# A change to a kernel

A Trainium2 kernel in raw Bass. Each change is traced through the code before it is run; then its result is given, and at the end why.

## The inputs

From the reference program:

~~~python
D_MODEL = 1024
BATCH = 1
SEQ = 1024
DEPTH = 2
N_MIXERS = 2
PLE_DIM = 256
CONV_DIM = D_MODEL
CONV_WIDTH = 31
HEAD_DIM = 64
HEADS_PER_GROUP = 8
DILATION_GROUPS = ((128, 1), (512, 4), (2048, 16))
N_GROUPS = len(DILATION_GROUPS)
QKV_DIM = N_GROUPS * HEADS_PER_GROUP * HEAD_DIM
ATTN_OUT_DIM = HEADS_PER_GROUP * HEAD_DIM
BLOCK = 128
ROPE_THETA = 500000.0
ROT_DIM = HEAD_DIM // 4
EPS = 1e-6
NEG_INF = -1e30
N_CONV_LAYERS = (DEPTH + 1) // 2
N_ATTN_LAYERS = DEPTH // 2
OUT_SCALE = (2.0 * DEPTH) ** -0.5
PLE_SCALE = 0.5
DEPTH_2 = 1
GRID_W = 64
NA_HEADS = 8
NA_HEAD_DIM = 64
NA_WIDTH = NA_HEADS * NA_HEAD_DIM
NA_ROWS = 8
NA_COLS = 16
RET_HEADS = 4
RET_QK_DIM = 64
RET_V_DIM = 2 * RET_QK_DIM
RET_QK_WIDTH = RET_HEADS * RET_QK_DIM
RET_V_WIDTH = RET_HEADS * RET_V_DIM
RET_CHUNK = 128
ROPE_BASE = 10000.0
MIX_WIDTH = NA_WIDTH + RET_V_WIDTH
IN_WIDTH = 3 * NA_WIDTH + 2 * RET_QK_WIDTH + 2 * RET_V_WIDTH
D_FF = 4 * D_MODEL
NEG = -1e30
F32 = jnp.float32
def setup_inputs(seed=0):
    out = dict(first_inputs(seed))
    for name, value in second_inputs(seed + 1).items():
        if name != "x":
            out[name + "_2"] = value
    return out
def setup_inputs(seed=0):
    import zlib
    import numpy as np
    out = dict(_drawn_inputs(seed))
    spreads = {}
    factors = {'norm_g': 8.0,
     'conv_dw_b': 6.37,
     'conv_ln_g': 8.0,
     'conv_ln_b': 8.0,
     'attn_q_norm': 8.0,
     'attn_k_norm': 8.0,
     'ple_norm_g': 64.0,
     'na_rpb_2': 200.0,
     'ret_norm_gain_2': 51.17,
     'norm_mix_2': 10.303,
     'norm_mlp_2': 51.744,
     'norm_final_2': 19.182}
    for name, (base, spread) in spreads.items():
        noise = np.random.default_rng([zlib.crc32(name.encode()), seed]).standard_normal(out[name].shape)
        drawn = base * np.exp(spread * noise) if base else spread * noise
        out[name] = __import__('jax').numpy.asarray(drawn.astype(out[name].dtype))
    for name, factor in factors.items():
        out[name] = (out[name] * factor).astype(out[name].dtype)
    return out
~~~

## The kernel

This version passes the check below. Parts that the changes do not touch are left out, as marked.

~~~python
from collections import defaultdict
from contextlib import ExitStack, contextmanager
import concourse.bass as bass
from concourse import mybir
F32 = mybir.dt.float32
F32R = mybir.dt.float32r
I32 = mybir.dt.int32
ALU = mybir.AluOpType
ACT = mybir.ActivationFunctionType
AX = mybir.AxisListType
P = 128
D = 1024
T = 1024
KT = D // P
HALF = 512
PLE_K = 2
# ... lines 17 to 22 stand in the diff
GRID_W = 64
NA_ROWS = 8
RET_HEADS = 4
FF_CHUNKS = 4
EPS = 1e-6
NEG = -1e30
SCALE = HD**-0.5
ROUND = 12582912.0
PI = 3.1415925
INV_TWO_PI = 0.15915494309189535
# ... lines 33 to 36 left out
POOL_TAPS = 11
# ... lines 38 to 40 left out
W_TILES = {"conv_in": 24, "conv_out": 8, "ple0": 8, "attn": PAIRS * 10, "attn_out": 4, "ple1": 8,
           "na": PAIRS * 3, "ret": 12, "mix_out": 8, "mlp": 64}
# ... lines 43 to 57 left out
class Tally:
# ... lines 59 to 63 left out
    def now(self, name, back=0):
        at = self.base[name] - back
        for i, per in self.loops:
            at = i * per.get(name, 0) + at
        return at
    def next(self, name, n=1):
        self.base[name] += n
        return self.now(name)
    @contextmanager
    def loop(self, eng, count, **per):
        start = dict(self.base)
        with eng.Fori(0, count) as i:
            self.loops.append((i, per))
            yield i
            self.loops.pop()
        found = {k: v - start.get(k, 0) for k, v in self.base.items() if v != start.get(k, 0)}
        assert found == per, f"one pass raises {found}"
        for k, v in per.items():
            self.base[k] = start.get(k, 0) + count * v
class Region:
    def __init__(self, nc, *spans):
        self.nc, self.spans = nc, [list(s) for s in spans]
    def take(self, name, shape, dt=F32):
        n = 4
        for x in shape[1:]:
            n *= x
        for span in self.spans:
            if span[1] - span[0] >= n:
                at = span[0]
                span[0] += -(-n // 32) * 32
                self.at = at
                return self.nc.alloc_sbuf_tensor_at(name, shape, dt, offset=at)
        raise ValueError(f"no room for {name}")
def build(nc, x, p, positions, vecs, dw, w, wp, rpb, decay, masks, na_masks, rot, mats, diffs, stats_dram, out,
          stop=99):
    with ExitStack() as ctx:
# ... lines 100 to 104 left out
        S = Semaphores()
# ... lines 106 to 108 left out
        KB = 1024
        X0, HA0, HB0, W0, M0 = base, base + 32 * KB, base + 96 * KB, base + 160 * KB, base + 184 * KB
# ... lines 111 to 124 left out
        ones = rm.take("ones", [P, P])
        ident = rm.take("ident", [P, P])
        head_ones = rm.take("head_ones", [P, P])
        perm = rm.take("perm", [P, P])
# ... lines 129 to 135 left out
        def col(name, k=0, n=1):
            return vec[:, VEC[name] + k:VEC[name] + k + n]
        def dcol(name, k):
            return vec[:, bass.ds(k + VEC[name], 1)]
        rc = Region(nc, (X0, HA0))
# ... lines 141 to 149 left out
        ry = Region(nc, (HB0, W0))
        Y = ry.take("Y", [P, KT, T])
        G = ry.take("G", [P, KT, T])
        def side(tag, at):
            a = Region(nc, (at + 28 * KB, at + 32 * KB)).take(f"p_{tag}0", [P, T])
            b = Region(nc, (at + 60 * KB, at + 64 * KB)).take(f"p_{tag}1", [P, T])
            return a, b
        ra = Region(nc, (HB0, W0), (free0, end))
        y_at = ra.take("y_at", [P, PAIRS, T])
        qT, kT, vT, q_in, k_in, cosT, sinT = (
# ... lines 160 to 165 stand in the diff
        st_x = ra.take("st_x", [P, GROUPS, GROUPS, BLOCKS, 2, 2])
        cw = ra.take("cw", [P, 3, GROUPS * GROUPS * BLOCKS * 2])
        q_root = ra.take("q_root", [P, T])
        at_q = Region(nc, (ra.at, ra.at + 4 * KB))
        sc = [at_q.take(f"sc{i}", [P, 2, 2 * P]) for i in range(2)]
# ... lines 171 to 178 stand in the diff
        nqT, nkT, nvT = (rmix.take(n, [P, T]) for n in ("nqT", "nkT", "nvT"))
        nV = rmix.take("nV", [P, BLOCKS, P])
        na_mask = rmix.take("na_mask", [P, NA_ALL + NA_INNER, GRID_W])
        bias = [rmix.take(f"bias{h}", [P, NA_ALL + NA_INNER, GRID_W]) for h in range(2)]
        nO = rmix.take("nO", [P, BLOCKS, 2, HD])
# ... lines 184 to 187 left out
        rr = Region(nc, (HA0 + 32 * KB, HB0), (free0, end))
# ... lines 189 to 193 left out
        d_neg = Region(nc, (rr.at, rr.at + 8 * KB)).take("d_neg", [P, SPAN])
# ... lines 195 to 198 left out
        p_a, p_b = side("A", HA0), side("B", HB0)
        AB = [ctx.enter_context(nc.psum_tensor(f"ps_{n}", [P, T], F32)) for n in "AB"]
        CD = [ctx.enter_context(nc.psum_tensor(f"ps_{n}", [P, T], F32)) for n in "CD"]
# ... lines 202 to 204 left out
        def attn_keys(g, b):
            own = (b, 1, P if g < 2 else 2 * P)
# ... lines 207 to 214 left out
        def stats_moves(tile, own, g):
            tile = tile.rearrange("p b h s -> p b (h s)")
            d = stats_dram[g]
            if own == 0:
                return [(tile, d.rearrange("(b p) s -> p b s", p=P))]
            if own == 1:
                return [(tile[:, c::2, :], d[c * HALF:(c + 1) * HALF].rearrange("(p r) s -> p r s", r=4))
                        for c in range(2)]
            d = d.rearrange("(i b r) s -> r i b s", b=BLOCKS, r=2)
            return [(tile[c * HD:(c + 1) * HD], d[c]) for c in range(2)]
        @block.sync
        def _(sp):
            n = Tally()
            def weight_pair(t):
                for q in range(2):
                    sp.wait_ge(S[f"w_ready{q}"], n.now(f"w_ready{q}"))
# ... lines 231 to 235 left out
            sp.dma_start(ones[:, :], mats[0]).then_inc(S["ones_loaded"], 16)
# ... lines 237 to 240 left out
            sp.dma_start(ident[:, :], mats[1]).then_inc(S["ident_loaded"], 16)
            sp.dma_start(head_ones[:, :], mats[2]).then_inc(S["head_ones_loaded"], 16)
            sp.dma_start(perm[:, :], mats[3]).then_inc(S["perm_loaded"], 16)
            with n.loop(sp, N_USE // 2 - 1, w_ready0=1, w_ready1=1) as i:
                weight_pair(i * 2 + 2)
            if stop == 2:
# ... lines 247 to 249 left out
                sp.wait_ge(S["stored"], 16 * PAIRS)
# ... lines 251 to 269 left out
        def _(pool):
# ... lines 271 to 273 left out
            def split_lo(q):
                pool.wait_ge(S["w_rounded"], n.next("w_rounded"))
                pool.tensor_tensor(w_lo[q][:, :, :], w_raw[q][:, :, :], w_hi[q][:, :, :].bitcast(F32),
                                   ALU.subtract).then_inc(S[f"w_ready{q}"], 1)
# ... lines 278 to 285 left out
            def add_taps(u, part, first=False):
                for j in range(ADD_ENDS[part], ADD_ENDS[part + 1]):
                    if j == 0:
                        pool.wait_ge(S["tap_product"], n.next("tap_product"))
                        if not first:
                            pool.wait_ge(S["y_ready"], n.now("y_ready"))
                            n.next("y_ready")
                    pool.wait_ge(S["tap_product"], n.next("tap_product"))
                    if j > 0:
                        pool.wait_ge(S["pool_tap"], n.now("pool_tap"))
                    pool.tensor_tensor(accp[u][:, :], (tap_out[0] if j == 0 else accp[u])[:, :],
                                       tap_out[(j + 1) % 2][:, :], ALU.add).then_inc(S["pool_tap"], 1)
# ... lines 298 to 313 left out
            for k in range(KT):
                pool.wait_ge(S["z_hi"], k + 1)
                pool.tensor_tensor(HA[1][:, k, :], Y[:, k, :], HA[0][:, k, :].bitcast(F32),
                                   ALU.subtract).then_inc(S["z_ready"], 1)
# ... lines 318 to 320 left out
            with n.loop(pool, (N_USE - W_TILES["conv_in"]) // 2 - 1, w_loaded0=16, w_loaded1=16, lin_done0=1,
                        lin_done1=1, w_rounded=2):
# ... lines 323 to 325 left out
            for i, k in enumerate(POOL_OUT):
                pool.wait_ge(S["out_gained"], i + 1)
                pool.tensor_tensor(X[:, k, :], X[:, k, :], rstd[:, :], ALU.mult).then_inc(S["pool_out_ready"], 1)
        @block.tensor
        def _(pe):
            n = Tally()
            def take_ab():
                b = n.ab
                n.ab ^= 1
                pe.wait_ge(S[f"ab_free{b}"], n.now(f"ab_free{b}"))
                n.next(f"ab_free{b}")
                return b
            def take_cd():
                b = n.cd
                n.cd ^= 1
                pe.wait_ge(S[f"cd_free{b}"], n.now(f"cd_free{b}"))
                n.next(f"cd_free{b}")
                return b
# ... lines 344 to 362 left out
            def column_sums(src, m, b, first=True, last=True):
                for c in range(2):
                    cols = slice(c * HALF, (c + 1) * HALF)
                    op = pe.matmul(CD[b][:, cols], m[:, :], src[:, cols], start=first, stop=last)
                return op
            def norm_stats():
                pe.wait_ge(S["ssum_added"], n.next("ssum_added", KT))
                column_sums(ssum, ones, take_cd()).then_inc(S["stats_done"], 1)
# ... lines 371 to 391 left out
            for k in range(KT):
                pe.wait_ge(S["y_sq_ready"], k + 1)
                column_sums((sq, ta)[k % 2], ones, b, k == 0, k == KT - 1).then_inc(S["y_sq_used"], 1)
# ... lines 395 to 427 left out
            def scores(u, keys, q, k):
# ... lines 429 to 436 left out
                op.then_inc(S["scores_done"], 1)
# ... lines 438 to 442 left out
            def values(u, b, keys, t, v):
                h, bq = UNITS[u]
                k0, nk = keys(bq)
                pe.wait_ge(S["turned_copied"], n.next("turned_copied"))
# ... lines 447 to 450 left out
            def attention(keys, q, k, v_t, s, t, v):
                slots = {}
                for u in range(len(UNITS) + 2):
# ... lines 454 to 457 left out
                    if 1 <= u <= len(UNITS):
                        pe.wait_ge(S["probs_ready"], n.next("probs_ready"))
# ... lines 460 to 464 left out
            def dilated(g):
                slots = {}
                for u in range(BLOCKS + 2):
                    if u < BLOCKS:
                        k0, nk, _ = attn_keys(g, u)
                        b = take_ab()
                        for h in range(2):
                            rows = slice(HD * h, HD * h + HD)
                            op = pe.matmul(AB[b][:, h * HALF:h * HALF + nk * P], qT[rows, u * P:(u + 1) * P],
                                           kT[rows, k0 * P:(k0 + nk) * P], start=True, stop=True)
                        op.then_inc(S["scores_done"], 1)
                    if u == 1:
                        turn(lambda c: vT[:, c * P:(c + 1) * P], BLOCKS)[1].then_inc(S["v_turned"], 1)
                    if 1 <= u <= BLOCKS:
                        pe.wait_ge(S["probs_ready"], n.next("probs_ready"))
# ... lines 480 to 482 left out
                    if u >= 2:
                        k0, nk, _ = attn_keys(g, u - 2)
                        pe.wait_ge(S["turned_copied"], n.next("turned_copied"))
                        for h in range(2):
                            for c in range(nk):
                                at = (h * nk + c) * P
                                op = pe.matmul(CD[slots[u - 2]][:, T - P + HD * h:T - P + HD * h + HD],
# ... lines 490 to 511 stand in the diff
                b = take_cd()
                for c in range(2):
                    half = CD[b][:, c * HALF:(c + 1) * HALF]
                    todo = [(0, 4 * c + i, half[:, i * P:(i + 1) * P], ident[:, :]) for i in range(4)]
                    todo += [(1, 2 * r + c, half.rearrange("p (t r) -> p r t", r=4)[:, r, :], ident[:, :])
                             for r in range(4)]
                    todo += [(2, r // 2, half.rearrange("p (t r) -> p r t", r=16)[:, r, :],
                              ident[:, (r % 2) * HD + c * 32:(r % 2) * HD + c * 32 + 32]) for r in range(16)]
                    for i, (g, blk, dst, sel) in enumerate(todo):
                        op = pe.matmul(dst, O[:, g, blk, :], sel, start=(i == 0), stop=(i == len(todo) - 1),
                                       skip_group_check=True)
                op.then_inc(S["combined"], 1)
            def pair(last):
                for g in range(GROUPS):
                    if g > 0:
                        qkv(g % 2, g)
                    pe.wait_ge(S["qk_ready"], n.next("qk_ready"))
                    dilated(g)
                linear(1, HA)
                if not last:
                    qkv(0, 0)
                combine()
# ... lines 534 to 541 stand in the diff
            if stop < 3:
                return
            def ys_ready(k):
                pe.wait_ge(S["ys_ready"], k + 1)
            def out_half(t, half, pre=None):
                if half == 0:
                    pe.wait_ge(S[f"w_ready{t}"], n.next(f"w_ready{t}"))
                b = take_ab()
                for k in range(PAIRS):
                    if pre:
                        pre(k)
                    op = products(b, t, YS, [k], w0=half * PAIRS, first=(k == 0), last=(k == PAIRS - 1))
# ... lines 554 to 566 left out
            with n.loop(pe, PAIRS // 2, w_ready0=3, w_ready1=3, ab_free0=19, ab_free1=19, cd_free0=18, cd_free1=18,
                        probs_ready=32, turned_copied=32, nO_scaled=2):
# ... lines 569 to 571 left out
                        .then_inc(S["combined"], 1)
                for t in range(2):
                    linear(t, HB)
                    linear(t ^ 1, HB)
                    if t == 1:
                        turn_out()
# ... lines 578 to 584 stand in the diff
                    pe.wait_ge(S[f"ab_free{b}"], n.now(f"ab_free{b}"))
                bq = linear(0, HB)
                bk = linear(1, HB)
                evacuated(bq)
                column_sums(rqT, perm, take_cd()).then_inc(S["rq_swapped"], 1)
                evacuated(bk)
                column_sums(rkT, perm, take_cd()).then_inc(S["rk_swapped"], 1)
# ... lines 592 to 596 left out
                v_copied = n.now(f"cd_free{turned}")
                pe.wait_ge(S["rqk_ready"], n.next("rqk_ready"))
                for h in range(2):
                    rows = slice(HD * h, HD * h + HD)
                    slots = []
                    for jt in range(BLOCKS + 1):
# ... lines 603 to 610 left out
                        if jt == 1:
                            pe.wait_ge(S[f"cd_free{turned}"], v_copied)
# ... lines 613 to 622 left out
                    pe.wait_ge(S[f"cd_free{out_b}"], n.now(f"cd_free{out_b}"))
                    column_sums(r_m1, ones, take_cd()).then_inc(S["r_sum"], 1)
# ... lines 625 to 631 left out
                    column_sums(r_root, ones, take_cd()).then_inc(S["r_var"], 1)
# ... lines 633 to 659 left out
        def _(act):
# ... lines 661 to 664 left out
            def after(name):
                act.wait_ge(S[name], n.next(name))
# ... lines 667 to 674 left out
            def next_cd():
                b = n.cd
                n.cd ^= 1
                n.next(f"cd_free{b}")
                return b, S[f"cd_free{b}"]
            def inverse_root(dst, b, scale, done):
                act.activation(dst, CD[b][:, :], ACT.Ln, scale=scale, bias=eps[:, :]).then_inc(S[f"cd_free{b}"], 1)
                act.wait_ge(S[f"cd_free{b}"], n.now(f"cd_free{b}"))
                act.activation(dst, dst, ACT.Exp, scale=-0.5).then_inc(S[done], 1)
# ... lines 684 to 687 left out
            def absorb(gain, hi, xs):
                settle()
                act.activation(hi, xs, ACT.Identity, scale=gain).then_inc(S["hi_ready"], 1)
                act.wait_ge(S["ssum_added"], n.now("ssum_added"))
# ... lines 692 to 711 left out
            def tap_products(u, c, part):
                if part == 0:
                    act.wait_ge(S["glu_ready"], n.next("glu_ready"))
                    act.wait_ge(S["tap_product"], n.now("tap_product"))
# ... lines 716 to 719 left out
                for j in range(TAP_ENDS[part], TAP_ENDS[part + 1]):
                    at = CONV_W - POOL_TAPS + j
                    if j != 1:
                        sums = 0 if j == 0 else max(j - 2, 1)
                        act.wait_ge(S["pool_tap"], n.now("pool_tap") + sums)
                    act.activation(tap_out[j % 2][:, :], ypad[u][:, at:at + T], ACT.Identity,
                                   scale=act_dw[:, at:at + 1]).then_inc(S["tap_product"], 1)
# ... lines 727 to 751 left out
            with n.loop(act, KT // 2 - 1, ab_free0=3, ab_free1=3, w_loaded0=48, w_loaded1=48, lin_done0=3,
                        lin_done1=3, glu_ready=2, act_dw_ready=2, pool_tap=2 * (POOL_TAPS - 1),
# ... lines 754 to 765 left out
            act.activation(ssum[:, :], CD[b][:, :], ACT.Identity, scale=1.0 / D).then_inc(free, 1)
# ... lines 767 to 774 left out
            for k in range(KT + 1):
                if k < KT:
                    after("ln_scaled")
                    act.activation(Y[:, k, :], Y[:, k, :], ACT.Silu, scale=col("ln_g", k),
                                   bias=col("ln_b", k)).then_inc(S["ln_silu"], 1)
# ... lines 780 to 816 left out
            def attention(keys, s, t, v, stats):
                def probabilities(u):
# ... lines 819 to 821 left out
                    act.activation(s[u % 2][:, 0:nk * P], s[u % 2][:, 0:nk * P], ACT.Exp, scale=-1.0,
                                   bias=stats(h, bq, 0), accum_out=stats(h, bq, 1)).then_inc(S["probs_ready"], 1)
# ... lines 824 to 827 left out
                act.copy(v[:, :, :].rearrange("p b d -> p (b d)"), CD[b][:, :]).then_inc(free, 1)
                for u in range(len(UNITS)):
# ... lines 830 to 834 left out
                    act.copy(t[u % 2][:, 0:nk * P], CD[b][:, 0:nk * P]).then_inc(S["turned_copied"], 1)
# ... lines 836 to 839 left out
            def dilated(g):
                def probabilities(u):
                    nk = attn_keys(g, u)[1]
                    after_ab()
                    for h in range(2):
                        s = sc[u % 2][:, h, 0:nk * P]
                        op = act.activation(s, s, ACT.Exp, scale=-1.0, bias=st[:, g, u, h, 0:1],
                                            accum_out=st[:, g, u, h, 1:2])
                    op.then_inc(S["probs_ready"], 1)
# ... lines 849 to 852 left out
                act.copy(V[:, :, :].rearrange("p b d -> p (b d)"), CD[b][:, :]).then_inc(free, 1)
                for u in range(BLOCKS):
# ... lines 855 to 857 left out
                    if u >= 2:
                        after("unit_done")
                    act.copy(pt[u % 2][:, 0:2 * nk * P], CD[b][:, 0:2 * nk * P]).then_inc(S["turned_copied"], 1)
                    if u + 2 < BLOCKS:
                        probabilities(u + 2)
# ... lines 863 to 893 stand in the diff
                after("shift_ready")
                act.activation(cw[:, 0, :], cw[:, 0, :], ACT.Exp).then_inc(S["share_ready"], 1)
                if not last:
                    roots()
# ... lines 898 to 906 stand in the diff
            pair(PAIRS - 1, last=True)
            if stop < 3:
                return
            b = n.cd ^ 1
            act.wait_ge(S[f"cd_free{b}"], n.now(f"cd_free{b}"))
            for k in range(PAIRS):
# ... lines 913 to 919 left out
            def load_bias(pair):
                for h in range(2):
                    for d0, count, at in ((1, NA_ALL, 0), (3, NA_INNER, NA_ALL)):
                        for par in (1, 0):
                            row = (pair * 2 + h) * RPB_HEAD + ((d0 - par) * RPB_ROW + RPB_COLS // 2)
                            src = bass.AP(tensor=rpb.tensor, offset=row,
                                          ap=[[RPB_COLS - 1, GRID_W], [RPB_ROW, count], [1, GRID_W]])
                            act.dma_start(bias[h][par * GRID_W:(par + 1) * GRID_W, at:at + count, :], src) \
                                .then_inc(S["bias_loaded"], 16)
            n.next("combined", PAIRS)
            with n.loop(act, PAIRS // 2, ab_free0=19, ab_free1=19, cd_free0=18, cd_free1=18, v_turned=2,
                        turned=32, unit_done=32, combined=2) as i:
                for t in range(2):
# ... lines 933 to 937 left out
                              lambda h, bq, w: nst[:, h, w, bq:bq + 1])
                    if t == 0:
                        load_bias(pair + 1)
                    after("combined")
                    b, free = next_cd()
# ... lines 943 to 949 stand in the diff
            act.wait_ge(S["decay_loaded"], 16)
            act.activation(lg[:, :, :], lg[:, :, :], ACT.Exp).then_inc(S["gamma_ready"], 1)
            act.wait_ge(S["gamma_ready"], 1)
            act.activation(lg[:, :, :], lg[:, :, :], ACT.Ln, scale=-1.0, bias=1.0).then_inc(S["gamma_ready"], 1)
            act.wait_ge(S["gamma_ready"], 2)
            with n.loop(act, RET_HEADS // 2, ab_free0=11, ab_free1=11, cd_free0=5, cd_free1=5, v_turned=2,
# ... lines 956 to 958 left out
                def gate(h):
                    pass_ab()
                    after_ab()
                    g = mix[:, i * 2 + h + PAIRS, :]
# ... lines 963 to 967 left out
                def values_turned():
                    after("v_turned")
                    b, free = next_cd()
                    act.copy(rV[:, :, :].rearrange("p b d -> p (b d)"), CD[b][:, :]).then_inc(free, 1)
                def head_out():
# ... lines 973 to 975 left out
                    act.activation(r_m1[:, :], CD[b][:, :], ACT.Identity, scale=SCALE).then_inc(free, 1)
                def squares():
                    b, free = next_cd()
                    act.wait_ge(free, n.now(f"cd_free{b}"))
# ... lines 980 to 1003 left out
            for k in range(KT):
                if k >= PAIRS:
                    act.wait_ge(S["r_out"], k - PAIRS + 1)
# ... lines 1007 to 1011 left out
            def up():
                for t in range(KT):
                    after_ab()
                    act.wait_ge(S["u_ready"], n.now("u_ready"))
# ... lines 1016 to 1023 left out
            act.wait_ge(S["u_ready"], n.now("u_ready"))
# ... lines 1025 to 1035 left out
        def _(dve):
            n = Tally()
            def after(name, count=1):
                dve.wait_ge(S[name], n.next(name, count))
# ... lines 1040 to 1044 left out
            def next_cd():
                b = n.cd
                n.cd ^= 1
                n.next(f"cd_free{b}")
                return b, S[f"cd_free{b}"]
# ... lines 1050 to 1052 left out
            def step(op):
                op.then_inc(S["dve_step"], 1)
                dve.wait_ge(S["dve_step"], n.next("dve_step"))
            def absorb(gain, h, k, xs):
                after("hi_ready")
                dve.scalar_tensor_tensor(h[1][:, k, :], xs, gain, h[0][:, k, :].bitcast(F32), ALU.mult,
                                         ALU.subtract).then_inc(S["h_ready"], 1)
                after("sq_ready")
                dve.wait_ge(S["ssum_added"], n.now("ssum_added"))
                dve.tensor_tensor(ssum[:, :], ssum[:, :], sq[:, :], ALU.add).then_inc(S["ssum_added"], 1)
# ... lines 1063 to 1079 left out
            def evacuate(dst, q, ps=None):
                after(f"lin_done{q}")
                b, free = next_ab()
                dve.tensor_tensor(dst, AB[b][:, :] if ps is None else ps(AB[b]),
                                  rstd[:, :] if ps is None else ps(rstd), ALU.mult).then_inc(free, 1)
# ... lines 1085 to 1087 left out
            def taps(u, c, part):
                for j in range(ENDS[part], ENDS[part + 1]):
                    tap, win = dw_col(c, j), ypad[u][:, j:j + T]
                    acc = (Y[:, c, :], acc1[:, :])[j % 2]
                    dve.wait_ge(S["dve_tap"], n.now("dve_tap", 1))
# ... lines 1093 to 1100 left out
                if part == 2:
                    dve.wait_ge(S["dve_tap"], n.now("dve_tap"))
                    dve.tensor_tensor(Y[:, c, :], Y[:, c, :], acc1[:, :], ALU.add).then_inc(S["dve_tap"], 1)
                    dve.wait_ge(S["dve_tap"], n.next("dve_tap"))
            def add_others(u, c):
                after("pool_tap", POOL_TAPS - 1)
                dve.tensor_tensor(Y[:, c, :], Y[:, c, :], accp[u][:, :], ALU.add).then_inc(S["y_ready"], 1)
                dve.wait_ge(S["y_ready"], n.next("y_ready"))
            def gated_values(u, q, between=lambda: None):
                b = evacuate(ypad[u][:, PAD:], q)
                dve.wait_ge(S[f"ab_free{b}"], n.now(f"ab_free{b}"))
# ... lines 1112 to 1147 left out
            dve.wait_ge(free, n.now(f"cd_free{b}"))
            for k in range(KT):
                dve.tensor_tensor(Y[:, k, :], Y[:, k, :], ssum[:, :], ALU.subtract).then_inc(S["y_centred"], 1)
# ... lines 1151 to 1153 left out
            for k in range(KT + 1):
                if k < KT:
                    dve.tensor_tensor(Y[:, k, :], Y[:, k, :], ssum[:, :], ALU.mult).then_inc(S["ln_scaled"], 1)
# ... lines 1157 to 1162 left out
            def absorb_sum(name, h, halves=False):
                clear_sum()
                per = dict(half_done=1, lin_done0=1) if halves else dict(lin_done0=1, lin_done1=1)
                def one(m, done):
                    after(done)
                    b, free = next_ab()
                    dve.tensor_tensor(X[:, m, :], X[:, m, :], AB[b][:, :], ALU.add).then_inc(free, 1)
                    dve.wait_ge(free, n.now(f"ab_free{b}"))
# ... lines 1171 to 1180 left out
            def gated_side(name, h):
# ... lines 1182 to 1184 left out
                with n.loop(dve, KT // 2, ab_free0=2, ab_free1=2, hi_ready=2, sq_ready=2, ssum_added=2, lin_done0=1,
                            lin_done1=1, side_gate=2, side_done=2, x_new=2) as i:
                    for t in range(2):
# ... lines 1188 to 1192 left out
                        dve.tensor_tensor(ta[:, :], AB[b][:, :], ta[:, :], ALU.mult).then_inc(free, 1)
                        dve.wait_ge(free, n.now(f"ab_free{b}"))
                        dve.tensor_tensor(X[:, m, :], X[:, m, :], ta[:, :], ALU.add).then_inc(S["x_new"], 1)
# ... lines 1196 to 1204 left out
            def attention(keys, s, bias_of, out_of, stats):
                def softmax_input(u):
# ... lines 1207 to 1213 left out
                    dve.tensor_tensor_reduce(s[u % 2][:, 0:nk * P], AB[b][:, 0:nk * P], bias_of(h, bq), -SCALE,
                                             3e38, ALU.add, ALU.min, stats(h, bq, 0)).then_inc(free, 1)
# ... lines 1216 to 1218 left out
                for u in range(len(UNITS)):
# ... lines 1220 to 1223 left out
                    dve.tensor_copy(out_of(*UNITS[u]), CD[b][:, OC:T]).then_inc(free, 1)
                after("turned", 2)
            def dilated(g):
                def softmax_input(u):
                    _, nk, m = attn_keys(g, u)
                    after("scores_done")
# ... lines 1230 to 1233 left out
                    for h in range(2):
                        op = dve.tensor_tensor_reduce(sc[u % 2][:, h, 0:nk * P],
                                                      AB[b][:, h * HALF:h * HALF + nk * P], mask[:, m:m + nk * P],
                                                      -SCALE, 3e38, ALU.add, ALU.min, st[:, g, u, h, 0:1])
# ... lines 1238 to 1241 left out
                for u in range(BLOCKS):
                    if u + 2 < BLOCKS:
                        softmax_input(u + 2)
                    after("unit_done")
                    b, free = next_cd()
# ... lines 1247 to 1269 stand in the diff
                after("sin_ready")
                dve.wait_ge(S["mask_loaded"], 16)
            def qkv(q, g, between=None):
                evacuate(q_in[:, :], q)
# ... lines 1274 to 1282 stand in the diff
                dve.tensor_tensor(grouped(g, vT), by_residue(g, AB[b]), by_residue(g, rstd), ALU.mult) \
                    .then_inc(free, 1)
            def pair(j, last):
                for g in range(GROUPS):
                    if g > 0:
# ... lines 1288 to 1290 left out
                after("stats_seen", 240)
                neg, den = (st_x[:, :, :, :, :, w].rearrange("p l g b h -> p l g (b h)") for w in range(2))
                least = cw[:, 1, 0:48].rearrange("p (l b) -> p l b", l=GROUPS)
                e = cw[:, 0, :].rearrange("p (l g b) -> p l g b", l=GROUPS, g=GROUPS)
                ed = cw[:, 2, :].rearrange("p (l g b) -> p l g b", l=GROUPS, g=GROUPS)
                step(dve.tensor_reduce(least, neg.rearrange("p l g b -> p l b g"), AX.X, ALU.min))
                for l in range(GROUPS):
                    op = dve.tensor_tensor(e[:, l], least[:, l].unsqueeze(1).to_broadcast([P, GROUPS, 16]),
                                           neg[:, l], ALU.subtract)
                    if l < GROUPS - 1:
                        step(op)
                op.then_inc(S["shift_ready"], 1)
                after("share_ready")
                for l in range(GROUPS):
                    step(dve.tensor_tensor(ed[:, l], e[:, l], den[:, l], ALU.mult))
                step(dve.tensor_reduce(least, ed.rearrange("p l g b -> p l b g"), AX.X, ALU.add))
                step(dve.reciprocal(least, least))
                for l in range(GROUPS):
                    step(dve.tensor_tensor(least[:, l], least[:, l], e[:, l, l], ALU.mult))
                for l in range(GROUPS):
                    o = O[:, l].rearrange("p b (h d) -> p (b h) d", h=2)
                    op = dve.tensor_tensor(o, o, least[:, l].unsqueeze(2).to_broadcast([P, 16, HD]), ALU.mult)
                    if l < GROUPS - 1:
                        step(op)
                op.then_inc(S["O_scaled"], 1)
                if not last:
                    qkv(0, 0)
                after("combined")
                after("gate_silu")
# ... lines 1320 to 1328 stand in the diff
            if stop < 3:
                dve.memset(ssum[:,0:1], 0.0).then_inc(S["dbg"],1)
                return
            for k in range(PAIRS):
                dve.wait_ge(S["ys_hi"], k + 1)
                dve.tensor_tensor(YS[1][:, k, :], y_at[:, k, :], YS[0][:, k, :].bitcast(F32),
                                  ALU.subtract).then_inc(S["ys_ready"], 1)
# ... lines 1336 to 1342 left out
            with n.loop(dve, PAIRS // 2, ab_free0=19, ab_free1=19, cd_free0=18, cd_free1=18, lin_done0=3, lin_done1=3,
                        bias_loaded=256, dve_step=6, scores_done=32, turned=32, unit_done=32):
                q = 0
                for _ in range(2):
# ... lines 1347 to 1349 left out
                    for h in range(2):
                        step(dve.scalar_tensor_tensor(bias[h][:, :, :], bias[h][:, :, :], 1.0 / SCALE,
# ... lines 1352 to 1360 left out
                    for b in range(2):
                        dve.wait_ge(S[f"cd_free{b}"], n.now(f"cd_free{b}"))
                    step(dve.reciprocal(nst[:, :, 1, :], nst[:, :, 1, :]))
                    scale = nst[:, :, 1, :].rearrange("p h b -> p b h").unsqueeze(3)
                    dve.tensor_tensor(nO[:, :, :, :], nO[:, :, :, :], scale.to_broadcast([P, BLOCKS, 2, HD]),
                                      ALU.mult).then_inc(S["nO_scaled"], 1)
                    next_cd()
            for b in range(2):
                dve.wait_ge(S[f"cd_free{b}"], n.now(f"cd_free{b}"))
# ... lines 1370 to 1372 left out
            with n.loop(dve, RET_HEADS // 2, ab_free0=11, ab_free1=11, cd_free0=5, cd_free1=5, lin_done0=3,
                        lin_done1=3, rq_swapped=1, rk_swapped=1, dve_step=9, diffs_loaded=32, decay_ready=2,
# ... lines 1375 to 1377 left out
                for name, t in (("rq_swapped", rqT), ("rk_swapped", rkT)):
# ... lines 1379 to 1381 left out
                    dve.tensor_tensor(r_m1[:, :], CD[b][:, :], rsin[:, :], ALU.mult).then_inc(free, 1)
                    dve.wait_ge(free, n.now(f"cd_free{b}"))
# ... lines 1384 to 1394 left out
                def less_mean():
                    after("r_sum")
                    b, free = next_cd()
                    dve.scalar_tensor_tensor(r_m1[:, :], CD[b][:, :], -1.0 / P, r_m1[:, :], ALU.mult,
                                             ALU.add).then_inc(free, 1)
                def finish(h):
# ... lines 1401 to 1404 left out
                    dve.scalar_tensor_tensor(gate, r_m1[:, :], dcol("ret_gain", i * 2 + h), gate, ALU.mult,
                                             ALU.mult).then_inc(S["r_out"], 1)
                    dve.wait_ge(S["r_out"], n.next("r_out"))
                def decayed(h):
                    after("decay_ready")
                    for jt in range(BLOCKS):
# ... lines 1411 to 1414 left out
                        at = (BLOCKS - 1 - jt) * P
                        dve.tensor_tensor(sd[:, jt % 2, :], AB[b][:, :], decay_t[:, at:at + T],
                                          ALU.mult).then_inc(free, 1)
# ... lines 1418 to 1438 left out
            for k in range(KT):
                dve.wait_ge(S["mix_hi"], k + 1)
                dve.tensor_tensor(HB[1][:, k, :], mix[:, k, :], HB[0][:, k, :].bitcast(F32),
                                  ALU.subtract).then_inc(S["mix_ready"], 1)
# ... lines 1443 to 1447 left out
            def up():
                for t in range(KT):
                    after(f"lin_done{t % 2}")
                    b, free = next_ab()
                    dve.scalar_tensor_tensor(ta[:, :], AB[b][:, :], 0.0, rstd[:, :], ALU.max,
                                             ALU.mult).then_inc(free, 1)
                    after("u_hi")
                    dve.tensor_tensor(HB[1][:, t, :], sq[:, :], HB[0][:, t, :].bitcast(F32),
                                      ALU.subtract).then_inc(S["u_ready"], 1)
            def down(t):
                after(f"lin_done{t % 2}")
                b, free = next_ab()
                dve.tensor_tensor(X[:, t, :], X[:, t, :], AB[b][:, :], ALU.add).then_inc(free, 1)
# ... lines 1461 to 1466 left out
            for t in range(KT + 1):
                if t < KT:
                    down(t)
                if t >= 1:
                    after("sq_ready")
                    dve.wait_ge(S["ssum_added"], n.now("ssum_added"))
                    dve.tensor_tensor(ssum[:, :], ssum[:, :], (sq, ta)[(t - 1) % 2][:, :],
                                      ALU.add).then_inc(S["ssum_added"], 1)
# ... lines 1475 to 1477 left out
            for k in DVE_OUT:
                dve.scalar_tensor_tensor(X[:, k, :], X[:, k, :], col("final", k), rstd[:, :], ALU.mult,
                                         ALU.mult).then_inc(S["out_ready"], 1)
def _tables():
# ... lines 1482 to 1484 left out
    own = np.where(i[None, :] <= i[:, None], 0, NEG)
    prev = np.where(i[None, :] >= i[:, None], 0, NEG)
    pair = np.where((i[None, :] <= i[:, None]) & (i[None, :] // HD == i[:, None] // HD), 0, NEG)
    masks = np.concatenate([prev, own, pair], axis=1).astype(f32)
    row, c = i // GRID_W, i % GRID_W
    first = np.clip(c - 8, 0, GRID_W - 16)
    k = np.arange(GRID_W)
    seen = (k[None, :] >= first[:, None]) & (k[None, :] < first[:, None] + 16)
    rows = np.arange(-4, 6)
    near = (rows[None, :] >= row[:, None] - 4) & (rows[None, :] < row[:, None] + 4)
    every = np.broadcast_to(seen[:, None, :], (P, NA_ALL, GRID_W))
    inner = seen[:, None, :] & near[:, :, None]
    na_masks = np.where(np.concatenate([every, inner], axis=1), 0, NEG).astype(f32)
    inv = 1.0 / (f32(10000.0) ** (np.arange(0, HD, 2, dtype=f32) / f32(HD)))
    ang = (inv.astype(f32)[i % HD % (HD // 2)][:, None] * np.arange(T, dtype=f32)[None, :]).astype(f32)
    rot = np.stack([np.cos(ang.astype(np.float64)), np.sin(ang.astype(np.float64))]).astype(f32)
    def swap(half):
        m = np.zeros((P, P), f32)
        for o in range(P):
            d = o % HD
            if d < half:
                m[o + half, o] = -1.0
            elif d < 2 * half:
# ... lines 1508 to 1518 stand in the diff
    def tiles(m):
        kk, mm = m.shape
        return np.ascontiguousarray(m.reshape(kk // P, P, mm // P, P).transpose(2, 1, 0, 3))
    masks, na_masks, rot, mats, diffs, inv_freq = _tables()
    ci, ai, wi = tiles(a["conv_w_in"][0]), tiles(a["attn_w_in"][0]), tiles(a["w_in_2"][0])
# ... lines 1524 to 1532 left out
    for j in range(PAIRS):
        w += [ai[k * 12 + g * 4 + j] for g in range(GROUPS) for k in range(3)] + [ai[36 + j]]
    w += list(ao) + list(ple[1])
    w += [wi[k * 4 + j] for j in range(PAIRS) for k in range(3)]
# ... lines 1537 to 1546 left out
    vecs = np.concatenate(
        [cols(v) for v in (a["norm_g"][0], a["ple_norm_g"][0], a["norm_g"][1], a["ple_norm_g"][1], a["norm_mix_2"][0],
                           a["norm_mlp_2"][0], a["norm_final_2"], a["conv_dw_b"][0], a["conv_ln_g"][0],
                           a["conv_ln_b"][0], a["ret_norm_gain_2"][0], np.tile(a["attn_q_norm"][0], 2),
                           np.tile(a["attn_k_norm"][0], 2), inv_freq)], axis=1)
    decay = np.stack([a["ret_decay_fwd_2"][0], a["ret_decay_bwd_2"][0]])
    out = {
# ... lines 1554 to 1560 left out
        "rpb": np.tile(a["na_rpb_2"][0], (1, 1, GRID_W)),
# ... lines 1562 to 1578 left out
~~~

## The check

Each version is built for the chip and then run in the instruction-level simulator with its race detector on. The run must end, and the outputs must be finite and agree with the reference within bounds. A version can fail by a data race, a semaphore race, a deadlock, NaN or inf, wrong values, a read of memory that it has not written, or a refusal by the build. The simulator fills memory that was never written with NaN and refuses most reads of bytes that still belong to an earlier tile. The race detector takes semaphore waits and drains, with what follows from them, as order. Queue order serves between TensorE's matmuls and transposes, except in the row-tile case below; on another engine it does not order a compute instruction's write after an earlier compute instruction's read, whatever the distance. It also counts as data races, when nothing orders them, two engines on one PSUM bank and 32-partition quadrant, reads included; two matmuls from different row tiles of one tiling mode into one bank and quadrant; and two Pool instructions in which different Q7 cores both read or both write the same 16 partitions, the cores being counted from each operand's start partition. A wait on an engine's compute instruction covers its earlier compute instructions. Most reads of SBUF or PSUM bytes last written under another tensor's name are refused, padding included.

## Change 1, to the kernel above

~~~diff
--- before.py
+++ after.py
@@ -17,6 +17,7 @@
 CONV_W = 31
 PAD = CONV_W - 1
 HD = 64
+ROT_HALF = HD // 8
 PAIRS = 4
 GROUPS = 3
 BLOCKS = T // P
@@ -160,6 +161,9 @@
             ra.take(n, [P, T]) for n in ("qT", "kT", "vT", "q_in", "k_in", "cosT", "sinT"))
         V = ra.take("V", [P, BLOCKS, P])
         O = ra.take("O", [P, GROUPS, BLOCKS, P])
+        in_o = Region(nc, (ra.at, ra.at + 12 * KB))
+        turn_of, turns = in_o.take("turn_of", [P, T]), in_o.take("turns", [P, T])
+        pos_i = in_o.take("pos_i", [P, T], I32)
         tmp = ra.take("tmp", [P, T])
         mask = ra.take("mask", [P, 3 * P])
         st = ra.take("st", [P, GROUPS, BLOCKS, 2, 2])
@@ -171,8 +175,6 @@
         k_root = ra.take("k_root", [P, T])
         at_k = Region(nc, (ra.at, ra.at + 4 * KB))
         pt = [at_k.take(f"pt{i}", [P, 4 * P]) for i in range(2)]
-        m1 = vT
-        pos_i = Region(nc, (HB0 + 16 * KB, W0)).take("pos_i", [P, T], I32)
         YS = split_pair("YS", HB0 + 32 * KB, PAIRS)
         rmix = Region(nc, (HA0, HB0), (free0, end))
         mix = rmix.take("mix", [P, KT, T])
@@ -490,22 +492,20 @@
                                                pt[u % 2][:, at:at + P], V[:, k0 + c, HD * h:HD * h + HD],
                                                start=(c == 0), stop=(c == nk - 1))
                         op.then_inc(S["unit_done"], 1)
-            def rope_parts(src, name):
+            def head_squares(name):
                 pe.wait_ge(S[name + "_sq"], n.next(name + "_sq"))
                 column_sums(tmp, head_ones, take_cd()).then_inc(S[name + "_sum"], 1)
-                pe.wait_ge(S[name + "_gained"], n.next(name + "_gained"))
-                column_sums(src, perm, take_cd()).then_inc(S[name + "_swapped"], 1)
             def qkv(q, g, first=False):
                 if first:
                     opening(q, HA)
                 else:
                     linear(q, HA)
                 linear(q ^ 1, HA)
-                rope_parts(q_in, "q")
+                head_squares("q")
                 pe.wait_ge(S[f"w_ready{q}"], n.next(f"w_ready{q}"))
                 b = take_ab()
                 products(b, q, HA, range(KT // 2), last=False)
-                rope_parts(k_in, "k")
+                head_squares("k")
                 products(b, q, HA, range(KT // 2, KT), first=False).then_inc(S[f"lin_done{q}"], 1)
             def combine():
                 pe.wait_ge(S["O_scaled"], n.next("O_scaled"))
@@ -534,8 +534,8 @@
             for name in ("head_ones_loaded", "perm_loaded", "ident_loaded"):
                 pe.wait_ge(S[name], 16)
             qkv(0, 0, first=True)
-            with n.loop(pe, PAIRS - 1, w_ready0=5, w_ready1=5, ab_free0=17, ab_free1=17, cd_free0=20, cd_free1=20,
-                        q_sq=3, q_gained=3, k_sq=3, k_gained=3, qk_ready=3, probs_ready=24, turned_copied=24,
+            with n.loop(pe, PAIRS - 1, w_ready0=5, w_ready1=5, ab_free0=17, ab_free1=17, cd_free0=17, cd_free1=17,
+                        q_sq=3, k_sq=3, qk_ready=3, probs_ready=24, turned_copied=24,
                         O_scaled=1):
                 pair(last=False)
             pair(last=True)
@@ -578,7 +578,6 @@
                     linear(t, HB)
                     attention(lambda bq: NA_KEYS[bq][:2], nqT, nkT, nvT, nsc, npt, nV)
                 turn_out()
-            pe.wait_ge(S["rperm_loaded"], 16)
             with n.loop(pe, RET_HEADS // 2, w_ready0=3, w_ready1=3, ab_free0=11, ab_free1=11, cd_free0=5, cd_free1=5,
                         rqk_ready=1, r_sq_ready=2):
                 def evacuated(b):
@@ -863,31 +862,37 @@
                 after("unit_done")
                 after("unit_done")
             def roots():
-                for name, src, root in (("q", q_in, q_root), ("k", k_in, k_root)):
+                for name, src, root, dst in (("q", q_in, q_root, qT), ("k", k_in, k_root, kT)):
                     after_ab()
                     act.activation(tmp[:, :], src[:, :], ACT.Square).then_inc(S[name + "_sq"], 1)
                     act.activation(src[:, :], src[:, :], ACT.Identity, scale=col(name + "_gain")) \
                         .then_inc(S[name + "_gained"], 1)
+                    after(name + "_gained")
+                    for at in (0, HD):
+                        for d, e in ((0, ROT_HALF), (ROT_HALF, 0)):
+                            act.dma_start(dst[at + d:at + d + ROT_HALF, :], src[at + e:at + e + ROT_HALF, :]) \
+                                .then_inc(S[name + "_swapped"], 16)
                     after(name + "_sum")
                     b, _ = next_cd()
                     inverse_root(root[:, :], b, 1.0 / HD, name + "_root_ready")
-                    next_cd()
                 pass_ab()
             def pair(j, last):
+                def load_stats(g):
+                    act.wait_ge(S["stats_stored"], n.now("stats_stored"))
+                    for own in range(GROUPS):
+                        for dst, src in stats_moves(st_x[:, own, g], own, g):
+                            act.dma_start(dst, src).then_inc(S["stats_seen"], 16)
+                            n.next("stats_seen", 16)
                 for g in range(GROUPS):
                     if g > 0:
                         roots()
+                        load_stats(g - 1)
                     dilated(g)
                     act.wait_ge(S["probs_ready"], n.next("probs_ready", BLOCKS))
                     for src, dst in stats_moves(st[:, g], g, g):
                         act.dma_start(dst, src).then_inc(S["stats_stored"], 16)
                         n.next("stats_stored", 16)
-                act.wait_ge(S["stats_stored"], n.now("stats_stored"))
-                for own in range(GROUPS):
-                    for g in range(GROUPS):
-                        for dst, src in stats_moves(st_x[:, own, g], own, g):
-                            act.dma_start(dst, src).then_inc(S["stats_seen"], 16)
-                            n.next("stats_seen", 16)
+                load_stats(GROUPS - 1)
                 after_ab()
                 settle()
                 act.activation(y_at[:, j, :], y_at[:, j, :], ACT.Silu).then_inc(S["gate_silu"], 1)
@@ -898,9 +903,10 @@
                 next_cd()
             roots()
             after("angle_ready")
-            act.activation(cosT[:, :], qT[:, :], ACT.Sin, scale=0.5).then_inc(S["half_sin"], 1)
-            act.activation(sinT[:, :], qT[:, :], ACT.Sin).then_inc(S["sin_ready"], 1)
-            with n.loop(act, PAIRS - 1, ab_free0=17, ab_free1=17, cd_free0=20, cd_free1=20, q_sum=3, k_sum=3,
+            act.activation(cosT[:, :], turn_of[:, :], ACT.Sin, scale=0.5).then_inc(S["half_sin"], 1)
+            act.activation(sinT[:, :], turn_of[:, :], ACT.Sin).then_inc(S["sin_ready"], 1)
+            with n.loop(act, PAIRS - 1, ab_free0=17, ab_free1=17, cd_free0=17, cd_free1=17, q_sum=3, k_sum=3,
+                        q_gained=3, k_gained=3,
                         v_turned=3, turned=24, unit_done=24, probs_ready=24, stats_stored=80, stats_seen=240,
                         shift_ready=1) as j:
                 pair(j, last=False)
@@ -943,7 +949,6 @@
                     settle()
                     act.copy(mix[:, pair, :], CD[b][:, :]).then_inc(free, 1)
             act.wait_ge(free, n.now(f"cd_free{b}"))
-            act.dma_start(perm[:, :], mats[4]).then_inc(S["rperm_loaded"], 16)
             act.dma_start(rcos[:, :], rot[0]).then_inc(S["rcos_loaded"], 16)
             act.dma_start(rsin[:, :], rot[1]).then_inc(S["rsin_loaded"], 16)
             act.dma_start(lg[:, :, :], decay).then_inc(S["decay_loaded"], 16)
@@ -1247,23 +1252,22 @@
                     dve.tensor_copy(O[:, g, u, :], CD[b][:, T - P:T]).then_inc(free, 1)
                 after("turned", 2)
             def rope(name, src, root, dst, g):
-                after(name + "_swapped")
                 step(dve.tensor_tensor(src[:, :], src[:, :], cosT[:, :], ALU.mult))
-                b, free = next_cd()
-                dve.tensor_tensor(m1[:, :], CD[b][:, :], sinT[:, :], ALU.mult).then_inc(free, 1)
-                dve.wait_ge(free, n.now(f"cd_free{b}"))
-                step(dve.tensor_tensor(src[:, :], src[:, :], m1[:, :], ALU.add))
+                after(name + "_swapped", 4 * 16)
+                step(dve.tensor_tensor(dst[:, :], dst[:, :], sinT[:, :], ALU.mult))
+                step(dve.tensor_tensor(src[:, :], src[:, :], dst[:, :], ALU.add))
+                next_cd()
                 after(name + "_root_ready")
                 return dve.tensor_tensor(grouped(g, dst), by_residue(g, src), by_residue(g, root), ALU.mult)
             def rotary_tables():
                 dve.wait_ge(S["pos_loaded"], 16)
-                step(dve.tensor_copy(kT[:, :], pos_i[:, :]))
-                step(dve.tensor_scalar(qT[:, :], kT[:, :], col("inv_freq"), None, ALU.mult))
-                step(dve.tensor_scalar(kT[:, :], qT[:, :], INV_TWO_PI, ROUND, ALU.mult, ALU.add))
-                step(dve.tensor_scalar(kT[:, :], kT[:, :], ROUND, None, ALU.subtract))
+                step(dve.tensor_copy(turns[:, :], pos_i[:, :]))
+                step(dve.tensor_scalar(turn_of[:, :], turns[:, :], col("inv_freq"), None, ALU.mult))
+                step(dve.tensor_scalar(turns[:, :], turn_of[:, :], INV_TWO_PI, ROUND, ALU.mult, ALU.add))
+                step(dve.tensor_scalar(turns[:, :], turns[:, :], ROUND, None, ALU.subtract))
                 for part in TWO_PI_PARTS:
-                    step(dve.scalar_tensor_tensor(qT[:, :], kT[:, :], -part, qT[:, :], ALU.mult, ALU.add))
-                dve.tensor_scalar(qT[:, :], qT[:, :], PI, -PI, ALU.min, ALU.max).then_inc(S["angle_ready"], 1)
+                    step(dve.scalar_tensor_tensor(turn_of[:, :], turns[:, :], -part, turn_of[:, :], ALU.mult, ALU.add))
+                dve.tensor_scalar(turn_of[:, :], turn_of[:, :], PI, -PI, ALU.min, ALU.max).then_inc(S["angle_ready"], 1)
                 after("half_sin")
                 step(dve.tensor_tensor(cosT[:, :], cosT[:, :], cosT[:, :], ALU.mult))
                 step(dve.tensor_scalar(cosT[:, :], cosT[:, :], -2.0, 1.0, ALU.mult, ALU.add))
@@ -1274,9 +1278,7 @@
                 evacuate(k_in[:, :], q ^ 1)
                 if between:
                     between()
-                next_cd()
                 step(rope("q", q_in, q_root, qT, g))
-                next_cd()
                 rope("k", k_in, k_root, kT, g).then_inc(S["qk_ready"], 1)
                 after(f"lin_done{q}")
                 b, free = next_ab()
@@ -1320,9 +1322,11 @@
                 b, free = next_cd()
                 dve.tensor_tensor(y_at[:, j, :], CD[b][:, :], y_at[:, j, :], ALU.mult).then_inc(free, 1)
                 dve.wait_ge(free, n.now(f"cd_free{b}"))
+            for dst in (qT, kT):
+                step(dve.memset(dst[:, :], 0.0))
             qkv(0, 0, rotary_tables)
-            with n.loop(dve, PAIRS - 1, ab_free0=17, ab_free1=17, cd_free0=20, cd_free1=20, lin_done0=5, lin_done1=5,
-                        q_swapped=3, k_swapped=3, q_root_ready=3, k_root_ready=3, dve_step=28, scores_done=24,
+            with n.loop(dve, PAIRS - 1, ab_free0=17, ab_free1=17, cd_free0=17, cd_free1=17, lin_done0=5, lin_done1=5,
+                        q_swapped=192, k_swapped=192, q_root_ready=3, k_root_ready=3, dve_step=34, scores_done=24,
                         turned=24, unit_done=24, stats_seen=240, share_ready=1, gate_silu=1, combined=1) as j:
                 pair(j, last=False)
             pair(PAIRS - 1, last=True)
@@ -1508,11 +1512,12 @@
                 m[o - half, o] = 1.0
         return m
     heads = (i[:, None] // HD == i[None, :] // HD).astype(f32)
-    mats = np.stack([np.ones((P, P), f32), np.eye(P, dtype=f32), heads, swap(8), swap(HD // 2)])
+    mats = np.stack([np.ones((P, P), f32), np.eye(P, dtype=f32), heads, swap(HD // 2)])
     span = T + (BLOCKS - 1) * P
     diffs = (np.arange(span)[None, :] - (BLOCKS - 1) * P - i[:, None]).astype(f32)
     rope_inv = 1.0 / (f32(500000.0) ** (np.arange(0, 16, 2, dtype=f32) / f32(16)))
-    inv_freq = np.where(i % HD < 16, rope_inv.astype(f32)[i % 8], 0).astype(f32)
+    sign = np.where(i % HD < ROT_HALF, -1, 1)
+    inv_freq = np.where(i % HD < 2 * ROT_HALF, sign * rope_inv.astype(f32)[i % ROT_HALF], 0).astype(f32)
     return masks, na_masks, rot, mats, diffs, inv_freq
 def _layout(a):
     import numpy as np
~~~

### Trace

1. The hunks in order.
 - `ROT_HALF = HD // 8` = 8 is added.
 - `in_o` overlays O (12 KB) with `turn_of`, `turns` and `pos_i`. The alias `m1 = vT` and the old `pos_i` go.
 - PE: `rope_parts` becomes `head_squares`, without the `_gained` wait and the perm matmul. The cd_free constants go 20 to 17, and the `rperm_loaded` wait goes.
 - ACT `roots`: waits on its own `_gained`, issues four DMAs from q_in/k_in into qT/kT with `_swapped` += 16 each, and drops one `next_cd`. `load_stats(g)` runs per group. The Sin inputs move, and the perm reload goes.
 - DVE `rope`: `src *= cosT` comes first, then the `_swapped` wait for 64, `dst *= sinT`, `src += dst`. The tables move to turn_of/turns, and memsets of qT and kT are added. Loop constants change.
 - Tables: the perm matrix for rope leaves `mats`, and inv_freq takes a sign.

2. Space of the overlay. `ra.at` after O is O's own offset. O has 3·8·128·4 = 12288 bytes, and three [P, 1024] four-byte tiles fill exactly that. In span (HB0, W0): y_at 16 KB, seven 4 KB tiles to 44, V to 48, O 48 to 60, tmp 60 to 64. Nothing is added to the footprint. Reads of O come after DVE writes O[:, g, u], so names are rewritten first. The `pos_i` load line is left out, and its timing cannot be judged.

3. Counts for CD. Per qkv there were 4 takes and there are now 2 (q sum, k sum). Three per pair remove 6, or 3 per bank pair, so 20 becomes 17. ACT takes one per name in `roots`; DVE calls one `next_cd` in each `rope`, having dropped the two in `qkv`. The three engines agree.

4. Counts for the others. Each rope gained one `step` (2 to 3). Six ropes per pair give 28 + 6 = 34. `_swapped` is 4·16·3 = 192. `q_gained=3` is now consumed by ACT and no longer by PE. Stats: 1 + 2 + 2 = 5 moves, times 3 groups, times 16 = 240 seen, and 80 stored. All match the loop constants.

5. Is qT free when the swap DMA writes it? In pair, `roots()` for g = 1 follows `dilated(0)` on ACT, whose end has `after("unit_done")` twice, so all eight `unit_done` are taken. PE reads qT in the scores before those values matmuls, so a completed `unit_done` covers the reads. The same holds for kT. For g = 0 of the next pair, ACT has passed the same waits. This closes.

6. Memset against the first swap. `step(dve.memset(dst...))` completes before `evacuate(q_in)`. ACT's `after_ab()` waits for the evacuation, and the DMA follows. Rows outside 0..15 of each head hold zero the first time and finite old values afterwards, multiplied by sinT = sin(0) = 0. The signed inv_freq gives -sin on rows 0 to 7 and +sin on 8 to 15, with cos unaffected. The values are right if the order is right.

7. Is `q_in` stable while the swap DMAs read it? ACT writes:
 `act.activation(src[:, :], src[:, :], ACT.Identity, scale=col(name + "_gain"))`, waits for `_gained`, then issues `act.dma_start(dst[at + d:...], src[at + e:at + e + ROT_HALF, :])` four times.
 The source rows for at = 0 are 8..15 and 0..7; for at = 64, 72..79 and 64..71. The DMAs finish only when `q_swapped` reaches 64. The Trainium skill's DMA page says only the full increment means all data landed, and an issue gives no completion.

8. What DVE does on those rows. In `rope` the first instruction is `step(dve.tensor_tensor(src[:, :], src[:, :], cosT[:, :], ALU.mult))`, which writes all 128 partitions of q_in. Only after that comes `after(name + "_swapped", 4 * 16)`. The old code had `after(name + "_swapped")` ahead of the multiply. Does another wait stand between? In `qkv` the lines are `evacuate(q_in)`, `evacuate(k_in)`, `if between: between()`, `step(rope("q", ...))`.

9. First trip (g = 0, `rotary_tables` as `between`). It ends with `after("sin_ready")`. ACT raises `sin_ready` after `roots()`, so Square and gain on q_in and k_in are ordered before the multiply. The swap DMAs are not: `roots` waits on `_gained`, `_sum` and cd_free, none of which counts `_swapped`, and the Sin instructions do not wait for it either. The multiply writes rows 0..15 and 64..79 of q_in with the four DMA reads unordered. A race is thus present at the first qkv.

10. Middle trip (g = 1, no `between`). DVE goes from `evacuate(k_in)`, which waits on `lin_done` and an ab bank, to the multiply of q_in. ACT's `after_ab()` for q only lets ACT start Square after the evacuation; nothing holds DVE until Square and gain are done. The multiply therefore also races with ACT's read (Square) and in-place write (Identity) of q_in. If the multiply came first, Square would sum cosine-scaled values and the swap would move them. The last trip, g = 2 of pair 3, is the same, and k_in has the same shape: its rope starts after q's, whose `q_swapped` wait says nothing of `k_gained` or `k_swapped`.

11. Could `after(name + "_root_ready")` help? It stands after the multiply, the swap wait and the add, just before the final product. It orders nothing earlier.

12. Remaining places. `tmp` is rewritten for k after ACT took `q_sum`, so PE has finished reading it. `st_x` loads for g = 0 come after ACT passed the next pair's evacuations, which follow DVE's last st_x reads. `perm` is loaded once under `perm_loaded`, which PE waits for before qkv. The new DMAs are plain fp32 SBUF copies of 8 partitions on the ACT queue, a legal form.

13. Forecast. The counts balance, so no deadlock is expected, and no refusal shows in the printed lines. The unordered DVE multiply against the swap DMAs' reads is present on every schedule from the first rope, and from g = 1 against ACT's Square and gain too. Wrong values could follow, but the race detector should report first.

Verdict before the run: it fails with a data race (chance of passing: 3 in 100).

### Result

The version failed with a data race.

~~~text
RaceCondition: Single-core race (core 0)
WRITE(q_in_87) without proper synchronization with prior op READ(q_in_87) that updates q_swapped to 16, but this WRITE only waited on q_swapped >= 0. The prior op is SDMA packets on HWDGE queue of Activation (qActDynamicHW) engines 0,1,2,3,4,5,6,7 (#21 on engine 0).
Prior Instruction I-8023 : ACT DMACopy wait:S[q_gained]>=1 out=[dt.float32@qT_84_set:[[1024, 8], [1, 1024]]] in=[dt.float32@q_in_87_set+8192:[[1024, 8], [1, 1024]]] queue=qActDynamicHW mode=Copy oob_is_err=True cce_op=AluOpType.bypass single_packet=False ant_dge_precooked=False  update:S[q_swapped]+=16
Current Instruction I-10436 : DVE TensorTensor wait:S[mask_loaded]>=16 out=[dt.float32@q_in_87_set:[[1024, 128], [1, 1024]]] in=[dt.float32@q_in_87_set:[[1024, 128], [1, 1024]], dt.float32@cosT_89_set:[[1024, 128], [1, 1024]]] op=AluOpType.mult  update:S[dve_step]++1
~~~

## Trying a fix

Steps 7 to 10 found this. The write of `q_in` is the `cosT` multiply on DVE; the prior read is ACT's swap DMA, whose `q_swapped` first adds 16. The multiply waited for 0 because the change placed it ahead of the wait for 64. That wait must come first, for `k_in` too.

~~~diff
--- before.py
+++ after.py
@@ -1253,6 +1253,6 @@
                 after("turned", 2)
             def rope(name, src, root, dst, g):
+                after(name + "_swapped", 4 * 16)
                 step(dve.tensor_tensor(src[:, :], src[:, :], cosT[:, :], ALU.mult))
-                after(name + "_swapped", 4 * 16)
                 step(dve.tensor_tensor(dst[:, :], dst[:, :], sinT[:, :], ALU.mult))
                 step(dve.tensor_tensor(src[:, :], src[:, :], dst[:, :], ALU.add))
~~~

The full 64 means all four copies have landed. Each was issued after `_gained`, which covers Square and the gain, so the multiply follows every ACT access to `q_in` or `k_in`, in every group. Counts stay the same, and `roots` reaches its copies without waiting for `rope`, so no cycle arises. Remaining risk is a later fault hidden by the early stop, in `load_stats`, the overlay on `O` or the single `perm` load; the traced orders there hold. Chance of passing: 87 in 100.

The patched version passed the check.

The pass confirms the moved wait for `q_in` and `k_in`, since both go through `rope`, and it cures the fault; the patched version was not run on a chip. It gives up the overlap of the `cosT` multiply with the swap copies. "the traced orders there hold" says too much: step 2 could not judge the `pos_i` load, whose line is left out. The overlay and `load_stats` passed only together with the rest.

## Why change 1 failed

A compute engine's write to bytes that copies read has to be ordered after those copies are complete, which here their full count shows, by the rule that step 7 takes from the Trainium skill. Before the change, `after(name + "_swapped")` stood ahead of the multiply and counted the matmul that read the tile after `_gained`.

A chip could be harmed: the multiply can change rows that a DMA has still to read.

The trace in hindsight. The forecast before the run was right. Steps 8 and 9 decided it and hold: the multiply before the `_swapped` wait, and `sin_ready` covering the gain but no swap.

Two details are false. Step 9 says that `rotary_tables` ends with `after("sin_ready")`; its last line is `dve.wait_ge(S["mask_loaded"], 16)`, which orders the swap no better. The wait on an ab bank that step 10 gives to `evacuate` is not in its printed lines, which show a wait on `lin_done` only.

Step 10's race with Square and gain from g = 1 is not in the message, which names a pair of the first qkv; the moved wait of the patched version orders that too. The pass agrees with the counts and the swap's sign in steps 3, 4 and 6. Step 2 rested partly on the left-out load of `pos_i`, and said so.

To carry over. When DMAs out of a tile replace another reader of it, check that the wait for their full count, or another order after their completion, comes before a compute engine's next write to the bytes that they read, and not merely before the first use of their result.
